# A change to a kernel

A Trainium2 kernel in raw Bass. Each change is traced through the code before it is run; then its result is given, and at the end why.

## The inputs

From the reference program:

~~~python
D_MODEL = 1024
BATCH = 1
SEQ = 1024
DEPTH = 1
CHUNK = 64
Q_BLOCK = 128
HEAD_DIM = 64
DA_HEADS = 4
DA_VDIM = 2 * HEAD_DIM
DA_QK_WIDTH = DA_HEADS * 2 * HEAD_DIM
DA_WIDTH = DA_HEADS * DA_VDIM
SB_HEADS = 8
SB_WIDTH = SB_HEADS * HEAD_DIM
MIX_WIDTH = DA_WIDTH + SB_WIDTH
IN_WIDTH = 2 * DA_QK_WIDTH + DA_WIDTH + 3 * SB_WIDTH
ROPE_THETA = 500000.0
ROPE_DIM = HEAD_DIM // 4
PEER_HEADS = 8
PEER_QDIM = 256
PEER_HALF = PEER_QDIM // 2
N_KEYS = 128
N_EXPERTS = N_KEYS * N_KEYS
PEER_TOPK = 16
PEER_TOKEN_BLOCK = 128
EPS = 1e-6
kernel_name = "hybrid_diffattn_stickbreaking_peer"
_drawn_inputs = setup_inputs
def setup_inputs(seed: int = 0) -> dict:
    key = jax.random.key(seed)
    ks = jax.random.split(key, 12)
    f32 = jnp.float32
    nrm = lambda k, shp, sc: jax.random.normal(k, shp, f32) * sc
    return {
        "x": nrm(ks[0], (BATCH, SEQ, D_MODEL), 1.0),
        "norm1_g": 1.0 + nrm(ks[1], (DEPTH, D_MODEL), 0.02),
        "w_in": nrm(ks[2], (DEPTH, D_MODEL, IN_WIDTH), D_MODEL ** -0.5),
        "da_qk_norm_g": 1.0 + nrm(ks[3], (DEPTH, 2, HEAD_DIM), 0.02),
        "da_lambda": nrm(ks[4], (DEPTH, 4, HEAD_DIM), 0.1),
        "da_subln_g": 1.0 + nrm(ks[5], (DEPTH, DA_VDIM), 0.02),
        "w_out": nrm(ks[6], (DEPTH, MIX_WIDTH, D_MODEL), MIX_WIDTH ** -0.5),
        "norm2_g": 1.0 + nrm(ks[7], (DEPTH, D_MODEL), 0.02),
        "peer_wq": nrm(ks[8], (DEPTH, D_MODEL, PEER_HEADS * PEER_QDIM), D_MODEL ** -0.5),
        "peer_keys": nrm(ks[9], (DEPTH, PEER_HEADS, 2, N_KEYS, PEER_HALF), PEER_HALF ** -0.5),
        "peer_u": nrm(ks[10], (DEPTH, N_EXPERTS, D_MODEL), D_MODEL ** -0.5),
        "peer_v": nrm(ks[11], (DEPTH, N_EXPERTS, D_MODEL), PEER_HEADS ** -0.5),
    }
def setup_inputs(seed=0):
    import zlib
    import numpy as np
    out = dict(_drawn_inputs(seed))
    spreads = {}
    factors = {'da_lambda': 126.824, 'da_subln_g': 2.898, 'norm2_g': 4.259}
    for name, (base, spread) in spreads.items():
        noise = np.random.default_rng([zlib.crc32(name.encode()), seed]).standard_normal(out[name].shape)
        drawn = base * np.exp(spread * noise) if base else spread * noise
        out[name] = __import__('jax').numpy.asarray(drawn.astype(out[name].dtype))
    for name, factor in factors.items():
        out[name] = (out[name] * factor).astype(out[name].dtype)
    return out
~~~

## The kernel

This version passes the check below. Parts that the changes do not touch are left out, as marked.

~~~python
import concourse.bass as bass
from concourse import mybir
from contextlib import ExitStack
F = mybir.dt.float32
R = mybir.dt.float32r
U32 = mybir.dt.uint32
ACT = mybir.ActivationFunctionType
ALU = mybir.AluOpType
AX = mybir.AxisListType
P = 128
T = 1024
D = 1024
C = D // P
TB = T // P
HALF = 512
PEER_HEADS = 8
# ... lines 17 to 23 stand in the diff
    G = 6
    ITEMS = 8
    HD = 64
    NH = HALF // HD
    ROT = HD // 4 // 2
    with ExitStack() as c:
        def sb(name, shape, dt=F):
            return c.enter_context(nc.sbuf_tensor(name, shape, dt))
        def sem(name):
            return c.enter_context(nc.semaphore(name))
# ... lines 34 to 86 left out
        def _(sp):
# ... lines 88 to 105 left out
            sp.dma_start(gain[:, :], norm_g_d.unsqueeze(0).to_broadcast([P, D])).then_inc(small_in, 16)
            sp.dma_start(qk_gain[:, :, :], qk_g_d.unsqueeze(0).to_broadcast([P, 2, HD])).then_inc(small_in, 16)
# ... lines 108 to 149 left out
        def _(act):
# ... lines 151 to 162 left out
            for tb in range(TB + 1):
                if tb < TB:
# ... lines 165 to 167 left out
                    act.activation(spare[:, :, :].rearrange("p a b -> p (a b)"), x[:, tb % 4], ACT.Square,
                                   accum_out=ss[:, tb:tb + 1]).then_inc(ss_ok, 1)
# ... lines 170 to 174 left out
            for g in range(G):
                for k in range(ITEMS):
# ... lines 177 to 183 left out
                    else:
                        slot = out_slot(stored)
                        act.wait_ge(pr_ok, n + 1)
                        act.activation(slot, pr_ps[:, n % 4], ACT.Copy,
                                       scale=HD ** -0.5 if g == 3 else 1.0).then_inc(st_ok, 1)
# ... lines 189 to 200 left out
        def _(dve):
# ... lines 202 to 219 left out
            for g in range(2):
# ... lines 221 to 228 left out
                flat = qk[:, g].rearrange("p b (h d) -> p (b h) d", d=HD)
# ... lines 230 to 297 left out
def route(nc, a_hi, a_lo, x_first, ident, x_d, w_out_d, norm_g_d, wq_d, keysT_d, h_d, score_d):
# ... lines 299 to 301 left out
    with ExitStack() as c:
        def sb(name, shape, dt=F):
            return c.enter_context(nc.sbuf_tensor(name, shape, dt))
        def sem(name):
            return c.enter_context(nc.semaphore(name))
# ... lines 307 to 310 left out
        xs = sb("xs", [P, 2, D])
# ... lines 312 to 328 left out
        added = sem("h_added")
# ... lines 330 to 344 left out
        def _(sp):
            def load_w(g):
                src = w_out_d[:, g * HALF:(g + 1) * HALF] if g < 2 else wq_d[:, (g - 2) * HALF:(g - 1) * HALF]
                if g:
                    sp.wait_ge(w_lo_ok, 4 * g)
                sp.dma_start(w_raw[:, :, :], src.rearrange("(c p) n -> p c n", p=P)).then_inc(w_in, 16)
            load_w(0)
            sp.dma_start(h[:, :, :], x_d.rearrange("(b p) n -> p b n", p=P)).then_inc(x_in, 16)
            sp.dma_start(gain[:, :], norm_g_d.unsqueeze(0).to_broadcast([P, D])).then_inc(small_in, 16)
# ... lines 354 to 356 left out
            for tb in range(TB):
                sp.wait_ge(added, TB + tb + 1)
# ... lines 359 to 373 left out
        def _(pool):
            pool.memset(neg_half[:, :], -0.5).then_inc(const_ok, 1)
            pool.wait_ge(const_ok, 1)
            def split_low(g):
                for part in range(4):
                    s = slice(2 * part, 2 * part + 2)
                    pool.wait_ge(w_hi_ok, g + 1)
                    pool.tensor_tensor(w_lo[:, g % 2, s], w_raw[:, s], w_hi[:, g % 2, s].bitcast(F),
                                       ALU.subtract).then_inc(w_lo_ok, 1)
# ... lines 383 to 393 left out
        def _(act):
            def split_high(g):
# ... lines 396 to 398 left out
                act.activation(w_hi[:, g % 2], w_raw[:, :, :], ACT.Copy).then_inc(w_hi_ok, 1)
            def squares(tb):
                act.wait_ge(added, TB + tb + 1)
                if tb >= 2:
                    act.wait_ge(tr_ok, tb - 1)
                act.activation(xs[:, tb % 2], h[:, tb], ACT.Square,
                               accum_out=ss[:, tb:tb + 1]).then_inc(ss_ok, 1)
            def take_block(tb):
                act.wait_ge(tr_ok, tb + 1)
                act.activation(a_hi[:, :, tb * P:(tb + 1) * P], tr_ps[:, :, :], ACT.Copy).then_inc(hi_ok, 1)
# ... lines 409 to 417 left out
            for n in range(SCORED):
# ... lines 419 to 421 left out
                act.activation(qT[:, n % 2], pr_ps[:, n % 4], ACT.Copy).then_inc(q_ok, 1)
# ... lines 423 to 425 left out
        def _(dve):
            def add(g, tb):
# ... lines 428 to 430 left out
                dve.tensor_tensor(h[:, tb, s], h[:, tb, s], pr_ps[:, n % 4], ALU.add).then_inc(added, 1)
            def mean(tb):
                dve.wait_ge(ss_ok, tb + 1)
                dve.tensor_scalar(ss[:, tb:tb + 1], ss[:, tb:tb + 1], 1.0 / D, EPS, ALU.mult,
# ... lines 435 to 441 stand in the diff
                dve.wait_ge(hi_ok, tb + 1)
                s = slice(tb * P, (tb + 1) * P)
                dve.tensor_tensor(a_lo[:, :, s], tr_ps[:, :, :], a_hi[:, :, s].bitcast(F),
                                  ALU.subtract).then_inc(lo_ok, 1)
            dve.wait_ge(x_in, 16)
            for tb in range(TB):
                add(0, tb)
# ... lines 449 to 463 left out
        def _(pe):
            def out_item(g, tb):
                n = ITEMS * g + tb
                if n >= 4:
                    pe.wait_ge(added, n - 3)
                rows = slice(tb * P, (tb + 1) * P)
                passes = [(a[:, ch, rows], w[:, g % 2, ch]) for ch in range(C)
# ... lines 471 to 473 left out
                last.then_inc(pr_ok, 1)
            def turn(tb):
                pe.wait_ge(xs_ok, tb + 1)
# ... lines 477 to 483 stand in the diff
                g, k = 2 + n // ITEMS, n % ITEMS
                if n >= 4:
                    pe.wait_ge(q_ok, n - 3)
                wide = slice((k % 2) * HALF, (k % 2) * HALF + HALF)
                cols = slice(k // 2 * P, k // 2 * P + P)
                passes = [(w[:, g % 2, ch, cols], a[:, ch, wide]) for ch in range(C)
# ... lines 490 to 517 left out
def hidden(nc, x_hi, x_lo, x_first, iota, iota16, ident, uT_d, u_d, score_d, hid_d, gate_d, pick_v, pick_act,
           blocks=TB):
    H = PEER_HEADS
    SLOTS = 16
    TOK = P // SLOTS
    BATCH = TOK // 2
    STAGE = 64
    PER = STAGE // TOK
# ... lines 526 to 537 stand in the diff
        stage = sb("stage", [P, 2, NK, STAGE])
        row_hot = sb("row_hot", [P, 2, BATCH, NK], R)
        col_hot = sb("col_hot", [P, 2, BATCH, NK])
        col_hi = sb("col_hi", [P, 2, BATCH, NK], R)
        col_lo = sb("col_lo", [P, 2, BATCH, NK], R)
        score = sb("score", [P, 2 * H, NK])
        cand = score.rearrange("p (h x) (y b) -> p h (x y) b", x=2, b=K)
        top = sb("top", [P, H, 2, K])
        top_ix = sb("top_ix", [P, H, 2, K], U32)
        top_ixf = sb("top_ixf", [P, H, 2, K])
# ... lines 548 to 554 stand in the diff
        row_t = sb("row_t", [P, P])
        col_t = sb("col_t", [P, P])
# ... lines 557 to 571 stand in the diff
        hid_ok = sem("hid_ok")
        hid_out = [sem("hid_out0"), sem("hid_out1")]
        col_ok = sem("col_ok")
        col_hi_ok = sem("col_hi_ok")
        col_lo_ok = sem("col_lo_ok")
        gate_mm = sem("gate_mm")
        gate_ok = sem("gate_ok")
        stage_out = [sem("stage_out0"), sem("stage_out1")]
        ranked = sem("ranked")
        looked = sem("looked")
# ... lines 582 to 727 stand in the diff
            def keys_first_values(tb):
                reached(score_in, 16 * (tb + 1))
                for h, half in streams:
                    last = dve.max(top[:, h, half, 0:8], score[:, 2 * h + half])
                last.then_inc(ranked, 1)
            def keys_first_indices(tb):
                reached(ranked, RANKS * tb + 1)
                for h, half in streams:
                    last = dve.max_index(top_ix[:, h, half, 0:8], top[:, h, half, 0:8], score[:, 2 * h + half])
# ... lines 737 to 753 left out
            def pair_sums(tb):
                reached(ranked, RANKS * tb + 5)
                dve.tensor_copy(top_ixf[:, :, :, :], top_ix[:, :, :, :])
                dve.tensor_tensor(cand[:, :, :, :], top[:, :, 0].unsqueeze(3).to_broadcast([P, H, K, K]),
                                  top[:, :, 1].unsqueeze(2).to_broadcast([P, H, K, K]),
                                  ALU.add).then_inc(ranked, 1)
# ... lines 760 to 776 left out
            def pairs_second(tb):
# ... lines 778 to 780 left out
                last.then_inc(tables, 1)
                dve.wait_ge(tables, TABLES * tb + 1)
                dve.tensor_tensor(share[:, :, :], best[:, :, :],
                                  best[:, :, 0:1].to_broadcast([P, H, K]), ALU.subtract).then_inc(ranked, 1)
# ... lines 785 to 792 left out
            def sum_shares(tb):
# ... lines 794 to 796 left out
                dve.tensor_reduce(total[:, 0], share[:, :, :], AX.X, ALU.add).then_inc(ranked, 1)
                dve.wait_ge(ranked, RANKS * tb + 13)
                dve.reciprocal(total[:, 1], total[:, 0]).then_inc(looked, 1)
                dve.wait_ge(looked, LOOKS * tb + 1)
                dve.tensor_tensor(share[:, :, :], share[:, :, :],
                                  total[:, 1].unsqueeze(2).to_broadcast([P, H, K]), ALU.mult)
            def look_up(tb, half):
                n = LOOKS * tb + 1 + 3 * half
                dve.wait_ge(looked, n)
                dve.tensor_tensor(cand[:, :, :, :], pick_partf[:, half].unsqueeze(3).to_broadcast([P, H, K, K]),
                                  iota16[:, :].unsqueeze(1).unsqueeze(1).to_broadcast([P, H, K, K]),
                                  ALU.is_equal).then_inc(looked, 1)
                dve.wait_ge(looked, n + 1)
                dve.tensor_tensor(cand[:, :, :, :], cand[:, :, :, :],
                                  top_ixf[:, :, half].unsqueeze(2).to_broadcast([P, H, K, K]),
                                  ALU.mult).then_inc(looked, 1)
# ... lines 813 to 823 stand in the diff
                dve.wait_ge(tables, TABLES * tb + 2)
                dve.tensor_tensor(g_lo[:, :], turn_ps[:, 2], g_hi[:, :].bitcast(F),
                                  ALU.subtract).then_inc(tables, 1)
                dve.wait_ge(tables, TABLES * tb + 3)
            def rank(tb, s):
# ... lines 829 to 853 left out
                    look_up(tb, 0)
                if s == 13:
# ... lines 856 to 902 stand in the diff
                pe.wait_ge(looked, LOOKS * (tb + 1))
# ... lines 904 to 943 stand in the diff
    HD = 64
    units = [(h, i) for h in range(HEADS_A) for i in range(TB)]
# ... lines 946 to 948 left out
    SCALE = HD ** -0.5
    LAMBDA_INIT = 0.8 - 0.6
    PER = 4
# ... lines 952 to 958 left out
    with ExitStack() as c:
        def sb(name, shape, dt=F):
            return c.enter_context(nc.sbuf_tensor(name, shape, dt))
        def sem(name):
            return c.enter_context(nc.semaphore(name))
# ... lines 964 to 1035 left out
        def _(sp):
# ... lines 1037 to 1042 left out
            sp.dma_start(lam[:, :, :], lam_d.unsqueeze(0).to_broadcast([P, 4, HD])).then_inc(small_in, 16)
            sp.dma_start(sub_g[:, :], sub_g_d.unsqueeze(0).to_broadcast([P, P])).then_inc(small_in, 16)
            load_pair(1)
            sp.dma_start(v[:, :, :], v_d.rearrange("(b p) n -> p b n", p=P)).then_inc(v_in, 16)
# ... lines 1047 to 1064 left out
        def _(act):
            def exps(u):
                h, i = units[u]
                for part in range(2):
# ... lines 1069 to 1072 left out
                    act.activation(prob[:, u % 3, part, 0:(i + 1) * P], s_ps[:, m % 2, 0:(i + 1) * P], ACT.Exp,
                                   scale=SCALE, bias=npeak[:, m % 4:m % 4 + 1],
                                   accum_out=zsum[:, u % 4, part:part + 1]).then_inc(p_ok, 1)
# ... lines 1076 to 1131 left out
        def _(dve):
# ... lines 1133 to 1238 left out
            def mix_low_b(k):
# ... lines 1240 to 1243 left out
                dve.tensor_tensor(mix_lo[rows, 4 + h // 2, s], o_half(k)[rows, :],
                                  mix_hi[rows, 4 + h // 2, s].bitcast(F), ALU.subtract).then_inc(lob_ok, 1)
# ... lines 1246 to 1253 left out
        def _(pe):
# ... lines 1255 to 1260 left out
            def scores_a(u):
                h, i = units[u]
                for part in range(2):
# ... lines 1264 to 1268 left out
                    scores(s_ps[:, m % 2], slice(part * HD, part * HD + HD), h % 2, i, mask_da).then_inc(s_ok, 1)
# ... lines 1270 to 1345 left out
                if n >= 2:
                    values_b(n - 2)
def weigh(nc, v_d, hid_d, gate_d, h_d, pick_v, pick_act, out_d):
# ... lines 1349 to 1355 stand in the diff
    with ExitStack() as c:
        def sb(name, shape, dt=F):
            return c.enter_context(nc.sbuf_tensor(name, shape, dt))
        def sem(name):
            return c.enter_context(nc.semaphore(name))
        acc = sb("acc", [P, TB, D])
        v_raw = sb("v_raw", [P, 2, J, D])
        v_hi = sb("v_hi", [P, 2, J, D], R)
        v_lo = sb("v_lo", [P, 2, J, D], R)
        act_in = sb("act_in", [P, 2, J, TD])
# ... lines 1366 to 1373 stand in the diff
        a_in = [sem("a_in0"), sem("a_in1")]
        gated = sem("gated")
        v_hi_ok = sem("v_hi_ok")
        v_lo_ok = sem("v_lo_ok")
        a_hi_ok = sem("act_hi_ok")
        a_lo_ok = sem("act_lo_ok")
        part_ok = sem("part_ok")
# ... lines 1381 to 1387 stand in the diff
        def _(sp):
            def load(p, s, first):
                g = 2 * p + s
                cols = bass.ds(J * g, J)
                if not first:
                    sp.wait_ge(a_lo_ok, g - 1)
                sp.dma_start(act_in[:, s], hid_d[cols].rearrange("j i t -> i j t")).then_inc(a_in[s], 16)
                sp.dma_start(gate_in[:, s], gate_d[:, :, cols, :].rearrange("q i j t -> i q j t"))\
                    .then_inc(a_in[s], 16)
                if not first:
                    sp.wait_ge(v_lo_ok, g - 1)
                sp.dma_start(v_raw[:, s], v_d[cols].rearrange("j i d -> i j d")).then_inc(v_in[s], 16)
            load(0, 0, True)
            load(0, 1, True)
            sp.dma_start(acc[:, :, :], h_d.rearrange("(b p) d -> p b d", p=P)).then_inc(h_in, 16)
# ... lines 1403 to 1413 stand in the diff
        def _(act):
            def high(p, s, first):
                g = 2 * p + s
                act.wait_ge(v_in[s], 16 * p + 16)
                if not first:
                    act.wait_ge(part_ok, DENSE * (g - 1))
                act.activation(v_hi[:, s], v_raw[:, s], ACT.Copy).then_inc(v_hi_ok, 1)
                act.wait_ge(gated, g + 1)
                act.activation(a_hi[:, s], act_in[:, s], ACT.Copy).then_inc(a_hi_ok, 1)
# ... lines 1423 to 1428 left out
        def _(pool):
            def low(p, s):
                g = 2 * p + s
                pool.wait_ge(pick_ok, g + 1)
                pool.wait_ge(v_hi_ok, g + 1)
                pool.tensor_tensor(v_lo[:, s], v_raw[:, s], v_hi[:, s].bitcast(F),
                                   ALU.subtract).then_inc(v_lo_ok, 1)
                pool.wait_ge(a_hi_ok, g + 1)
# ... lines 1437 to 1445 stand in the diff
        @block.vector
        def _(dve):
            def gates(p, s):
                dve.wait_ge(a_in[s], 32 * p + 32)
                a = act_in[:, s].rearrange("p j (q t) -> p j q t", t=STAGE)
                dve.tensor_tensor(a, a, gate_in[:, s].rearrange("p q j t -> p j q t"),
                                  ALU.mult).then_inc(gated, 1)
# ... lines 1453 to 1481 stand in the diff
            hand_out(0, 1)
            gates(0, 0)
            dve.wait_ge(h_in, 16)
            body(0, True, False)
            with dve.Fori(1, PAIRS - 1) as p:
                body(p, False, False)
            body(PAIRS - 1, False, True)
        @block.tensor
        def _(pe):
            def group(p, s, first):
# ... lines 1492 to 1494 left out
                for tb in range(DENSE):
                    if tb >= BANKS:
                        pe.wait_ge(added, DENSE * g + tb - BANKS + 1)
                    elif not first:
                        before = tb + BANKS if tb + BANKS < DENSE else tb
                        pe.wait_ge(added, DENSE * (g - 1) + before + 1)
# ... lines 1501 to 1513 left out
def load_constants(nc, pairs):
    with ExitStack() as c:
        const_in = c.enter_context(nc.semaphore("const_in"))
# ... lines 1517 to 1522 left out
def layer(nc, x, norm1_g, w_in, qk_norm_g, lam, subln_g, w_out, norm2_g, wq, keysT, uT, u, v, ident_d, iota_d,
          mask_da_d, mask_sb_d, cos_d, sin_d, out):
    def dram(name, shape):
        return nc.dram_tensor(name, shape, F, kind="Internal").ap()
    qT_d = dram("qT_d", [8, P, T])
    kT_d = dram("kT_d", [8, P, T])
    val_d = dram("val_d", [T, D])
    h_d = dram("h_d", [T, D])
    score_d = dram("score_d", [TB, P, 2 * PEER_HEADS * NK])
# ... lines 1532 to 1539 stand in the diff
            side_hi = sb("side_hi", [P, C, T], R)
            side_lo = sb("side_lo", [P, C, T], R)
            ident = sb("ident", [P, P])
            iota = sb("iota", [P, NK])
# ... lines 1544 to 1550 stand in the diff
        weigh(nc, v, hid_d, gate_d, h_d, pick_v, pick_act, out)
def kernel(x, norm1_g, w_in, da_qk_norm_g, da_lambda, da_subln_g, w_out, norm2_g, peer_wq, peer_keys,
           peer_u, peer_v):
# ... lines 1554 to 1593 left out
~~~

## The check

Each version is built for the chip and then run in the instruction-level simulator with its race detector on. The run must end, and the outputs must be finite and agree with the reference within bounds. A version can fail by a data race, a semaphore race, a deadlock, NaN or inf, wrong values, a read of memory that it has not written, or a refusal by the build. The simulator fills memory that was never written with NaN and refuses most reads of bytes that still belong to an earlier tile. The race detector takes semaphore waits and drains, with what follows from them, as order. Queue order serves between TensorE's matmuls and transposes, except in the row-tile case below; on another engine it does not order a compute instruction's write after an earlier compute instruction's read, whatever the distance. It also counts as data races, when nothing orders them, two engines on one PSUM bank and 32-partition quadrant, reads included; two matmuls from different row tiles of one tiling mode into one bank and quadrant; and two Pool instructions in which different Q7 cores both read or both write the same 16 partitions, the cores being counted from each operand's start partition. A wait on an engine's compute instruction covers its earlier compute instructions. Most reads of SBUF or PSUM bytes last written under another tensor's name are refused, padding included.

## Change 1, to the kernel above

~~~diff
--- before.py
+++ after.py
@@ -17,7 +17,8 @@
 K = 16
 NK = 128
 PICKS = PEER_HEADS * K
-TD = T - P
+GB = 2
+TD = T - GB * P
 LOW = -3.0e38
 EPS = 1e-6
 def project(nc, a_hi, a_lo, ident, cos_d, sin_d, x_d, norm_g_d, w_d, qk_g_d, qT_d, kT_d, v_d):
@@ -435,7 +436,7 @@
                                   ALU.add).then_inc(var_ok, 1)
             def scale(tb):
                 dve.wait_ge(rstd_ok, tb + 1)
-                dve.scalar_tensor_tensor(out=x_first[:, :] if tb == 0 else xs[:, tb % 2], in0=h[:, tb],
+                dve.scalar_tensor_tensor(out=x_first[:, tb] if tb < GB else xs[:, tb % 2], in0=h[:, tb],
                                          scalar=rstd[:, tb:tb + 1], in1=gain[:, :], op0=ALU.mult,
                                          op1=ALU.mult).then_inc(xs_ok, 1)
             def low(tb):
@@ -477,7 +478,7 @@
                 if tb >= 1:
                     pe.wait_ge(lo_ok, tb)
                 for ch in range(C):
-                    src = x_first if tb == 0 else xs[:, tb % 2]
+                    src = x_first[:, tb] if tb < GB else xs[:, tb % 2]
                     last = pe.transpose(tr_ps[:, ch], src[:, ch * P:(ch + 1) * P], ident[:, :])
                 last.then_inc(tr_ok, 1)
             def query_item(n):
@@ -526,12 +527,13 @@
     RANKS = 13
     LOOKS = 7
     W = TD // 2
+    NO_GATES = GB * SLOTS
     with ExitStack() as c:
         def sb(name, shape, dt=F):
             return c.enter_context(nc.sbuf_tensor(name, shape, dt))
         def sem(name):
             return c.enter_context(nc.semaphore(name))
-        u_raw = sb("u_raw", [P, 2, C, P])
+        u_raw = sb("u_raw", [P, C, P])
         u_hi = sb("u_hi", [P, 2, C, P], R)
         u_lo = sb("u_lo", [P, 2, C, P], R)
         hid = sb("hid", [P, 2, TD])
@@ -548,7 +550,7 @@
         best = sb("best", [P, H, K])
         pick = sb("pick", [P, H, K], U32)
         pick_part = sb("pick_part", [P, 2, H, K], U32)
-        pick_partf = sb("pick_partf", [P, 2, H, K])
+        pick_partf = top.rearrange("p h c k -> p c h k")
         expert = sb("expert", [P, 2, H, K])
         share = sb("share", [P, H, K])
         total = sb("total", [P, 2, H])
@@ -557,15 +559,15 @@
         g_hi = sb("g_hi", [P, P], R)
         g_lo = sb("g_lo", [P, P])
         tick = sb("tick", [P, 1])
-        pick_u = sb("pick_u", [P, PICKS], U32)
-        pick_share = sb("pick_share", [P, PICKS])
-        pick_now = sb("pick_now", [P, 2], U32)
-        found = sb("found", [P, 2, D])
+        pick_u = sb("pick_u", [P, GB, PICKS], U32)
+        pick_share = sb("pick_share", [P, GB, PICKS])
+        pick_now = sb("pick_now", [P, GB], U32)
+        found = sb("found", [P, GB, D])
         hid_ps = c.enter_context(nc.psum_tensor("hid_ps", [P, 2, 2, HALF], F))
         gate_ps = c.enter_context(nc.psum_tensor("gate_ps", [P, TOK, NK], F))
         turn_ps = c.enter_context(nc.psum_tensor("turn_ps", [P, 4, P], F))
         score_in = sem("score_in")
-        u_in = [sem("u_in0"), sem("u_in1")]
+        u_in = sem("u_in")
         u_hi_ok = sem("u_hi_ok")
         u_lo_ok = sem("u_lo_ok")
         hid_mm = sem("hid_mm")
@@ -582,146 +584,168 @@
         exped = sem("exped")
         turned = sem("turned")
         tables = sem("tables")
-        pick_ok = sem("pick_ok")
+        pick_ok = [sem("pick_ok0"), sem("pick_ok1")]
         found_in = [sem("found_in0"), sem("found_in1")]
-        dotted = sem("dotted")
+        dotted = [sem("dotted0"), sem("dotted1")]
         pick_gelu = sem("pick_gelu")
         block = c.enter_context(nc.Block())
         @block.sync
         def _(sp):
-            def load_u(j, s):
-                sp.dma_start(u_raw[:, s],
-                             uT_d[bass.ds(j, 1)].rearrange("o p c i -> p (o c) i")).then_inc(u_in[s], 16)
+            def load_u(j):
+                sp.dma_start(u_raw[:, :, :], uT_d[bass.ds(j, 1)].rearrange("o p c i -> p (o c) i"))\
+                    .then_inc(u_in, 16)
             def load_scores(tb):
                 sp.dma_start(score[:, :, :],
                              score_d[bass.ds(tb, 1)].rearrange("o t (h n) -> t (o h) n", n=NK))\
                     .then_inc(score_in, 16)
-            def body(tb, first, ahead, last):
+            def body(tb, first, second, ahead, last):
                 for s in range(SLOTS):
                     j = tb * SLOTS + s
                     if not (last and s >= SLOTS - 2):
-                        sp.wait_ge(u_lo_ok, j + 1)
-                        load_u(j + 2, s % 2)
-                    if first and s == 6:
+                        sp.wait_ge(u_lo_ok, j + 2)
+                        load_u(j + 2)
+                    if first and s == 7:
                         sp.wait_ge(looked, LOOKS)
                         load_scores(1)
-                    if s == (15 if first else 14) and ahead:
+                    if second and s == 1:
+                        sp.wait_ge(looked, LOOKS * 2)
+                        load_scores(2)
+                    if s == (15 if second else 14) and ahead and not first:
                         sp.wait_ge(looked, LOOKS * (tb + 2))
                         load_scores(tb + 2)
                     sp.wait_ge(hid_ok, j + 1)
                     sp.dma_start(hid_d[bass.ds(j, 1)].rearrange("o i t -> i (o t)"),
                                  hid[:, s % 2]).then_inc(hid_out[s % 2], 16)
-                    if not first and s % PER == PER - 1:
-                        sp.wait_ge(gate_ok, j - SLOTS + 1)
-                        sp.dma_start(gate_d[bass.ds(2 * tb - 2 + s // PER, 1)].rearrange("o i j t -> i (o j) t"),
+                    if not (first or second) and s % PER == PER - 1:
+                        sp.wait_ge(gate_ok, j - NO_GATES + 1)
+                        sp.dma_start(gate_d[bass.ds(2 * (tb - GB) + s // PER, 1)].rearrange("o i j t -> i (o j) t"),
                                      stage[:, s // PER]).then_inc(stage_out[s // PER], 16)
             load_scores(0)
-            load_u(0, 0)
-            load_u(1, 1)
-            body(0, True, True, False)
-            with sp.Fori(1, blocks - 2) as tb:
-                body(tb, False, True, False)
-            body(blocks - 2, False, False, False)
-            body(blocks - 1, False, False, True)
+            load_u(0)
+            sp.wait_ge(u_lo_ok, 1)
+            load_u(1)
+            body(0, True, False, True, False)
+            body(1, False, True, True, False)
+            with sp.Fori(2, blocks - 2) as tb:
+                body(tb, False, False, True, False)
+            body(blocks - 2, False, False, False, False)
+            body(blocks - 1, False, False, False, True)
             for s in range(2):
                 sp.wait_ge(hid_out[s], 16 * blocks * SLOTS // 2)
-                sp.wait_ge(stage_out[s], 16 * (blocks - 1))
+                sp.wait_ge(stage_out[s], 16 * (blocks - GB))
         @block.scalar
         def _(act):
             def exponents(tb):
                 act.wait_ge(ranked, RANKS * tb + 10)
                 act.activation(share[:, :, :], share[:, :, :], ACT.Exp).then_inc(exped, 1)
             def round_u(j, s, first):
-                act.wait_ge(u_in[s], 8 * (j - s) + 16)
+                act.wait_ge(u_in, 16 * (j + 1))
                 if not first:
                     act.wait_ge(hid_mm, j - 1)
-                act.activation(u_hi[:, s], u_raw[:, s], ACT.Copy).then_inc(u_hi_ok, 1)
-            def body(tb, first, second, last):
+                act.activation(u_hi[:, s], u_raw[:, :, :], ACT.Copy).then_inc(u_hi_ok, 1)
+            def col_high(j, s, first):
+                for b in range(2):
+                    act.wait_ge(col_ok, 2 * j + b + 1)
+                    if not first:
+                        act.wait_ge(gate_mm, j)
+                    for i in range(BATCH):
+                        t = s * TOK + BATCH * b + i
+                        last = act.activation(col_hi[:, b, i], col_hot[:, b, i], ACT.Copy,
+                                              scale=g_hi[:, t:t + 1].bitcast(F))
+                    last.then_inc(col_hi_ok, 1)
+            def body(tb, phase, last):
                 for s in range(SLOTS):
                     j = tb * SLOTS + s
                     if not (last and s == SLOTS - 1):
-                        round_u(j + 1, (s + 1) % 2, first and s == 0)
-                    if not (first and s < 2):
+                        round_u(j + 1, (s + 1) % 2, phase == 0 and s == 0)
+                    if phase == 0 and s == 6:
+                        exponents(0)
+                    if s == (15 if phase == 0 else 10) and not last:
+                        exponents(tb + 1)
+                    if phase >= GB:
+                        col_high(j - NO_GATES, s, phase == GB and s == 0)
+                    if not (phase == 0 and s < 2):
                         act.wait_ge(hid_out[s % 2], 8 * (j - s % 2))
                     act.wait_ge(hid_mm, j + 1)
                     act.activation(hid[:, s % 2].rearrange("p (h n) -> p h n", h=2),
                                    hid_ps[:, s % 2, :, 0:W], ACT.Gelu).then_inc(hid_ok, 1)
-                    if first and s == 5:
-                        exponents(0)
-                    if s == (13 if first else 10) and not last:
-                        exponents(tb + 1)
-                    if first:
+                    if phase < GB:
                         continue
-                    if not second and s % PER == 0:
-                        act.wait_ge(stage_out[s // PER], 16 * (tb - 1))
-                    act.wait_ge(gate_mm, j - SLOTS + 1)
+                    if phase > GB and s % PER == 0:
+                        act.wait_ge(stage_out[s // PER], 16 * (tb - GB))
+                    act.wait_ge(gate_mm, j - NO_GATES + 1)
                     t0 = (s % PER) * TOK
                     act.activation(stage[:, s // PER, :, t0:t0 + TOK].rearrange("p j t -> p t j"),
                                    gate_ps[:, :, :], ACT.Copy).then_inc(gate_ok, 1)
             round_u(0, 0, True)
-            body(0, True, False, False)
-            body(1, False, True, False)
-            with act.Fori(2, blocks - 1) as tb:
-                body(tb, False, False, False)
-            body(blocks - 1, False, False, True)
-            act.wait_ge(dotted, SLOTS * blocks)
-            act.activation(pick_act[:, :], pick_act[:, :], ACT.Gelu).then_inc(pick_gelu, 1)
+            for tb in range(GB + 1):
+                body(tb, tb, False)
+            with act.Fori(GB + 1, blocks - 1) as tb:
+                body(tb, GB + 1, False)
+            body(blocks - 1, GB + 1, True)
+            for g in range(GB):
+                act.wait_ge(dotted[g], PICKS)
+            act.activation(pick_act[:, :, :], pick_act[:, :, :], ACT.Gelu).then_inc(pick_gelu, 1)
         @block.gpsimd
         def _(pool):
-            def gather(s):
-                pool.indirect_dma_start(found[:, s % 2], None, u_d,
-                                        bass.IndirectOffsetOnAxis(ap=pick_now[:, s % 2:s % 2 + 1], axis=0))\
-                    .then_inc(found_in[s % 2], 16)
-            def body(tb, first, second):
+            def low_u(j, s):
+                pool.wait_ge(u_hi_ok, j + 1)
+                pool.tensor_tensor(u_lo[:, s % 2], u_raw[:, :, :], u_hi[:, s % 2].bitcast(F),
+                                   ALU.subtract).then_inc(u_lo_ok, 1)
+            def gather(g):
+                pool.indirect_dma_start(found[:, g], None, u_d,
+                                        bass.IndirectOffsetOnAxis(ap=pick_now[:, g:g + 1], axis=0))\
+                    .then_inc(found_in[g], 16)
+            def gathers(g, n, past):
+                for k in (n, n + 1):
+                    if 0 <= k < past:
+                        pool.wait_ge(pick_ok[g], k + 1)
+                        gather(g)
+            def body(tb, phase, last):
                 for s in range(SLOTS):
                     j = tb * SLOTS + s
-                    pool.wait_ge(u_hi_ok, j + 1)
-                    pool.tensor_tensor(u_lo[:, s % 2], u_raw[:, s % 2], u_hi[:, s % 2].bitcast(F),
-                                       ALU.subtract).then_inc(u_lo_ok, 1)
-                    if first:
-                        for n in (2 * (s - 7), 2 * (s - 7) + 1):
-                            if 0 <= n < SLOTS:
-                                pool.wait_ge(pick_ok, n + 1)
-                                gather(n)
-                        continue
-                    for b in range(2):
-                        t0 = s * TOK + BATCH * b
-                        pool.wait_ge(col_ok, 2 * (j - SLOTS) + b + 1)
-                        if not (second and s == 0):
-                            pool.wait_ge(gate_mm, j - SLOTS)
-                        if b == 1:
-                            pool.wait_ge(pick_ok, j + 1)
-                        pool.tensor_tensor(col_lo[:, b], col_hot[:, b],
-                                           g_lo[:, t0:t0 + BATCH].unsqueeze(2).to_broadcast([P, BATCH, NK]),
-                                           ALU.mult).then_inc(col_lo_ok, 1)
-                    gather(s)
-            body(0, True, False)
-            body(1, False, True)
-            with pool.Fori(2, blocks) as tb:
-                body(tb, False, False)
+                    if not (last and s == SLOTS - 1):
+                        low_u(j + 1, s + 1)
+                    if phase == 0:
+                        gathers(0, 2 * (s - 7), SLOTS)
+                    elif phase == 1:
+                        gathers(0, j, j + 1)
+                        gathers(1, 2 * s, NO_GATES)
+                    else:
+                        for b in range(2):
+                            t0 = s * TOK + BATCH * b
+                            pool.wait_ge(col_ok, 2 * (j - NO_GATES) + b + 1)
+                            if not (phase == GB and s == 0):
+                                pool.wait_ge(gate_mm, j - NO_GATES)
+                            pool.wait_ge(pick_ok[b], j + 1)
+                            pool.tensor_tensor(col_lo[:, b], col_hot[:, b],
+                                               g_lo[:, t0:t0 + BATCH].unsqueeze(2).to_broadcast([P, BATCH, NK]),
+                                               ALU.mult).then_inc(col_lo_ok, 1)
+                            gather(b)
+            low_u(0, 0)
+            for tb in range(GB + 1):
+                body(tb, tb, False)
+            with pool.Fori(GB + 1, blocks - 1) as tb:
+                body(tb, GB + 1, False)
+            body(blocks - 1, GB + 1, True)
         @block.vector
         def _(dve):
             streams = [(h, half) for h in range(H) for half in range(2)]
             wide = iota[:, :].unsqueeze(1).to_broadcast([P, BATCH, NK])
-            def one_hots(tb, s, second):
-                j = (tb - 1) * SLOTS + s
+            def one_hots(tb, s, first):
+                j = (tb - GB) * SLOTS + s
                 for b in range(2):
                     t0 = s * TOK + BATCH * b
-                    if not (second and s == 0):
+                    if not first:
                         dve.wait_ge(gate_mm, j)
                         dve.wait_ge(col_lo_ok, 2 * j - 1 + b)
+                        dve.wait_ge(col_hi_ok, 2 * j - 1 + b)
                     dve.tensor_tensor(row_hot[:, b], wide,
                                       row_t[:, t0:t0 + BATCH].unsqueeze(2).to_broadcast([P, BATCH, NK]),
                                       ALU.is_equal)
                     dve.tensor_tensor(col_hot[:, b], wide,
                                       col_t[:, t0:t0 + BATCH].unsqueeze(2).to_broadcast([P, BATCH, NK]),
                                       ALU.is_equal).then_inc(col_ok, 1)
-                for b in range(2):
-                    t0 = s * TOK + BATCH * b
-                    dve.wait_ge(col_ok, 2 * j + b + 1)
-                    dve.tensor_tensor(col_hi[:, b], col_hot[:, b],
-                                      g_hi[:, t0:t0 + BATCH].bitcast(F).unsqueeze(2)
-                                      .to_broadcast([P, BATCH, NK]), ALU.mult).then_inc(col_hi_ok, 1)
             def reached(semaphore, value):
                 dve.wait_ge(semaphore, value)
                 dve.memset(tick[:, :], 0.0)
@@ -813,11 +837,11 @@
                 dve.wait_ge(looked, n + 2)
                 dve.tensor_reduce(expert[:, half], cand[:, :, :, :], AX.X, ALU.add).then_inc(looked, 1)
             TABLES = 3
-            def read_tables(tb, second):
-                dve.wait_ge(turned, tb)
-                if not second:
-                    dve.wait_ge(col_hi_ok, 2 * SLOTS * (tb - 1))
-                    dve.wait_ge(col_lo_ok, 2 * SLOTS * (tb - 1))
+            def read_tables(tb, first):
+                dve.wait_ge(turned, tb - GB + 1)
+                if not first:
+                    dve.wait_ge(col_hi_ok, 2 * SLOTS * (tb - GB))
+                    dve.wait_ge(col_lo_ok, 2 * SLOTS * (tb - GB))
                 dve.tensor_copy(row_t[:, :], turn_ps[:, 0])
                 dve.tensor_copy(col_t[:, :], turn_ps[:, 1])
                 dve.tensor_copy(g_hi[:, :], turn_ps[:, 2]).then_inc(tables, 1)
@@ -856,47 +880,56 @@
                     look_up(tb, 1)
             def flat(t):
                 return t.rearrange("p h k -> p (h k)")
-            def keep_picks():
-                dve.wait_ge(looked, LOOKS)
-                dve.scalar_tensor_tensor(out=pick_u[:, :], in0=flat(expert[:, 0]), scalar=float(NK),
+            def keep_picks(g):
+                dve.wait_ge(looked, LOOKS * (g + 1))
+                dve.scalar_tensor_tensor(out=pick_u[:, g], in0=flat(expert[:, 0]), scalar=float(NK),
                                          in1=flat(expert[:, 1]), op0=ALU.mult, op1=ALU.add)
-                dve.scalar_tensor_tensor(out=pick_v[:, :], in0=flat(expert[:, 1]), scalar=float(NK),
+                dve.scalar_tensor_tensor(out=pick_v[:, g], in0=flat(expert[:, 1]), scalar=float(NK),
                                          in1=flat(expert[:, 0]), op0=ALU.mult, op1=ALU.add)
-                dve.tensor_copy(pick_share[:, :], flat(share[:, :, :])).then_inc(tables, 1)
-                dve.wait_ge(tables, 2)
-                for n in range(2):
-                    dve.tensor_copy(pick_now[:, n:n + 1], pick_u[:, n:n + 1]).then_inc(pick_ok, 1)
+                dve.tensor_copy(pick_share[:, g], flat(share[:, :, :])).then_inc(tables, 1)
+                dve.wait_ge(tables, TABLES * g + 2)
+                dve.tensor_copy(pick_now[:, g:g + 1], pick_u[:, g, 0:1]).then_inc(pick_ok[g], 1)
                 dve.memset(tick[:, :], 0.0).then_inc(tables, 1)
-                dve.wait_ge(tables, 3)
-            def dot(n, s, last):
-                dve.wait_ge(found_in[s % 2], 8 * (n - s % 2) + 16)
-                dve.scalar_tensor_tensor(out=found[:, s % 2], in0=found[:, s % 2], scalar=1.0, in1=x_first[:, :],
+                dve.wait_ge(tables, TABLES * g + 3)
+            def dot(g, n, last):
+                dve.wait_ge(found_in[g], 16 * (n + 1))
+                dve.scalar_tensor_tensor(out=found[:, g], in0=found[:, g], scalar=1.0, in1=x_first[:, g],
                                          op0=ALU.mult, op1=ALU.mult,
-                                         accum_out=pick_act[:, bass.ds(n, 1)]).then_inc(dotted, 1)
+                                         accum_out=pick_act[:, g, bass.ds(n, 1)]).then_inc(dotted[g], 1)
                 if not last:
-                    dve.wait_ge(dotted, n + 1)
-                    dve.tensor_copy(pick_now[:, s % 2:s % 2 + 1], pick_u[:, bass.ds(n + 2, 1)]).then_inc(pick_ok, 1)
-            def body(tb, first, second, last):
+                    dve.wait_ge(dotted[g], n + 1)
+                    dve.tensor_copy(pick_now[:, g:g + 1], pick_u[:, g, bass.ds(n + 1, 1)]).then_inc(pick_ok[g], 1)
+            def body(tb, phase, last):
                 for s in range(SLOTS):
-                    if not first:
-                        one_hots(tb, s, second)
-                    if not (first and s == 0):
-                        dot(tb * SLOTS + s - 1, s - 1, last and s == SLOTS - 1)
+                    j = tb * SLOTS + s
+                    if phase == 1 and s:
+                        dot(1, 2 * s - 1, False)
+                    if phase >= GB:
+                        one_hots(tb, s, phase == GB and s == 0)
+                    if not (phase == 0 and s == 0):
+                        dot(0, j - 1, False)
                     if not last:
                         rank(tb + 1, s)
-                if not last:
-                    read_tables(tb + 1, first)
+                    if phase == 1:
+                        dot(1, 2 * s, False)
+                    if phase >= GB:
+                        dot(1, j - 1, False)
+                if phase == 0:
+                    keep_picks(1)
+                elif not last:
+                    read_tables(tb + 1, phase == 1)
             for s in range(SLOTS):
                 rank(0, s)
-            keep_picks()
-            body(0, True, False, False)
-            body(1, False, True, False)
-            with dve.Fori(2, blocks - 1) as tb:
-                body(tb, False, False, False)
-            body(blocks - 1, False, False, True)
-            dot(blocks * SLOTS - 1, SLOTS - 1, True)
+            keep_picks(0)
+            for tb in range(GB + 1):
+                body(tb, tb, False)
+            with dve.Fori(GB + 1, blocks - 1) as tb:
+                body(tb, GB + 1, False)
+            body(blocks - 1, GB + 1, True)
+            for g in range(GB):
+                dot(g, PICKS - 1, True)
             dve.wait_ge(pick_gelu, 1)
-            dve.tensor_tensor(pick_act[:, :], pick_act[:, :], pick_share[:, :], ALU.mult)
+            dve.tensor_tensor(pick_act[:, :, :], pick_act[:, :, :], pick_share[:, :, :], ALU.mult)
         @block.tensor
         def _(pe):
             def turn(tb):
@@ -904,40 +937,40 @@
                 for n, src in enumerate((expert[:, 0], expert[:, 1], share[:, :, :])):
                     last = pe.transpose(turn_ps[:, n], src.rearrange("p h k -> p (h k)"), ident[:, :])
                 last.then_inc(turned, 1)
-            def body(tb, first, second, last):
+            def body(tb, phase, last):
                 for s in range(SLOTS):
                     j = tb * SLOTS + s
                     pe.wait_ge(u_lo_ok, j + 1)
-                    if not (first and s < 2):
+                    if not (phase == 0 and s < 2):
                         pe.wait_ge(hid_ok, j - 1)
                     n = 0
                     for ch in range(C):
                         for w, x in ((u_hi, x_hi), (u_hi, x_lo), (u_lo, x_hi)):
                             for half in range(2):
                                 mm = pe.matmul(hid_ps[:, s % 2, half, 0:W], w[:, s % 2, ch],
-                                               x[:, ch, P + half * W:P + (half + 1) * W],
+                                               x[:, ch, GB * P + half * W:GB * P + (half + 1) * W],
                                                start=n == 0, stop=n == 3 * C - 1)
                             n += 1
                     mm.then_inc(hid_mm, 1)
-                    if s == (15 if first else 14) and not last:
+                    if s == (15 if phase == 1 else 14) and phase and not last:
                         turn(tb + 1)
-                    if first:
+                    if phase < GB:
                         continue
-                    if not (second and s == 0):
-                        pe.wait_ge(gate_ok, j - SLOTS)
+                    if not (phase == GB and s == 0):
+                        pe.wait_ge(gate_ok, j - NO_GATES)
                     for t in range(TOK):
                         b, i = t // BATCH, t % BATCH
                         if i == 0:
-                            pe.wait_ge(col_hi_ok, 2 * (j - SLOTS) + b + 1)
-                            pe.wait_ge(col_lo_ok, 2 * (j - SLOTS) + b + 1)
+                            pe.wait_ge(col_hi_ok, 2 * (j - NO_GATES) + b + 1)
+                            pe.wait_ge(col_lo_ok, 2 * (j - NO_GATES) + b + 1)
                         pe.matmul(gate_ps[:, t], row_hot[:, b, i], col_hi[:, b, i], start=True, stop=False)
                         mm = pe.matmul(gate_ps[:, t], row_hot[:, b, i], col_lo[:, b, i], start=False, stop=True)
                     mm.then_inc(gate_mm, 1)
-            body(0, True, False, False)
-            body(1, False, True, False)
-            with pe.Fori(2, blocks - 1) as tb:
-                body(tb, False, False, False)
-            body(blocks - 1, False, False, True)
+            for tb in range(GB + 1):
+                body(tb, tb, False)
+            with pe.Fori(GB + 1, blocks - 1) as tb:
+                body(tb, GB + 1, False)
+            body(blocks - 1, GB + 1, True)
 def attend(nc, ident, mask_da_d, mask_sb_d, mix_hi, mix_lo, lam_d, sub_g_d, qT_d, kT_d, v_d):
     HEADS_A = 4
     HEADS_B = 8
@@ -1349,7 +1382,7 @@
     J = 2
     STAGE = 64
     GROUPS = NK // J
-    DENSE = TB - 1
+    DENSE = TB - GB
     PICK = PICKS // GROUPS
     PAIRS = GROUPS // 2
     BANKS = 4
@@ -1366,8 +1399,8 @@
         gate_in = sb("gate_in", [P, 2, TD // STAGE, J, STAGE])
         a_hi = sb("act_hi", [P, 2, J, TD], R)
         a_lo = sb("act_lo", [P, 2, J, TD], R)
-        pick_now = sb("pick_now4", [P, 2, PICK], U32)
-        found = sb("found4", [P, 2, PICK, D])
+        pick_now = sb("pick_now4", [P, 2, GB, PICK], U32)
+        found = sb("found4", [P, 2, GB, PICK, D])
         part = c.enter_context(nc.psum_tensor("part", [P, BANKS, D], F))
         h_in = sem("h_in")
         v_in = [sem("v_in0"), sem("v_in1")]
@@ -1381,7 +1414,7 @@
         added = sem("acc_added")
         pick_ok = sem("pick_ok4")
         found_in = [sem("found4_in0"), sem("found4_in1")]
-        picked = sem("picked")
+        picked = [sem("picked0"), sem("picked1")]
         out_ok = sem("out_ok")
         block = c.enter_context(nc.Block())
         @block.sync
@@ -1403,11 +1436,11 @@
             with sp.Fori(1, PAIRS) as p:
                 load(p, 0, False)
                 load(p, 1, False)
-            for tb in list(range(1, TB)) + [0]:
-                if tb:
-                    sp.wait_ge(added, DENSE * (GROUPS - 1) + tb)
+            for tb in list(range(GB, TB)) + list(range(GB)):
+                if tb >= GB:
+                    sp.wait_ge(added, DENSE * (GROUPS - 1) + tb - GB + 1)
                 else:
-                    sp.wait_ge(picked, PICKS)
+                    sp.wait_ge(picked[tb], PICKS)
                 sp.dma_start(out_d[tb * P:(tb + 1) * P, :], acc[:, tb]).then_inc(out_ok, 16)
             sp.wait_ge(out_ok, 16 * TB)
         @block.scalar
@@ -1437,9 +1470,10 @@
                 pool.tensor_tensor(a_lo[:, s], act_in[:, s], a_hi[:, s].bitcast(F),
                                    ALU.subtract).then_inc(a_lo_ok, 1)
                 for n in range(PICK):
-                    pool.indirect_dma_start(found[:, s, n], None, v_d.rearrange("j i d -> (j i) d"),
-                                            bass.IndirectOffsetOnAxis(ap=pick_now[:, s, n:n + 1], axis=0))\
-                        .then_inc(found_in[s], 16)
+                    for b in range(GB):
+                        pool.indirect_dma_start(found[:, s, b, n], None, v_d.rearrange("j i d -> (j i) d"),
+                                                bass.IndirectOffsetOnAxis(ap=pick_now[:, s, b, n:n + 1], axis=0))\
+                            .then_inc(found_in[s], 16)
             with pool.Fori(0, PAIRS) as p:
                 low(p, 0)
                 low(p, 1)
@@ -1453,29 +1487,33 @@
             def adds(g, first, last):
                 for n in range(first, last):
                     dve.wait_ge(part_ok, DENSE * g + n + 1)
-                    dve.tensor_tensor(acc[:, 1 + n], acc[:, 1 + n], part[:, n % BANKS], ALU.add).then_inc(added, 1)
+                    dve.tensor_tensor(acc[:, GB + n], acc[:, GB + n], part[:, n % BANKS], ALU.add).then_inc(added, 1)
             def add_pick(p, s, n, first):
                 k = PICK * (2 * p + s) + n
-                dve.wait_ge(found_in[s], 16 * PICK * (p + 1))
-                if not first:
-                    dve.wait_ge(picked, k)
-                dve.scalar_tensor_tensor(out=acc[:, 0], in0=found[:, s, n], scalar=pick_act[:, bass.ds(k, 1)],
-                                         in1=acc[:, 0], op0=ALU.mult, op1=ALU.add).then_inc(picked, 1)
+                dve.wait_ge(found_in[s], 16 * GB * PICK * (p + 1))
+                for b in range(GB):
+                    if not first:
+                        dve.wait_ge(picked[b], k)
+                    dve.scalar_tensor_tensor(out=acc[:, b], in0=found[:, s, b, n],
+                                             scalar=pick_act[:, b, bass.ds(k, 1)], in1=acc[:, b],
+                                             op0=ALU.mult, op1=ALU.add).then_inc(picked[b], 1)
             def hand_out(p, s):
                 if not (isinstance(p, int) and p == 0):
-                    dve.wait_ge(picked, PICK * (2 * p + s - 1))
-                dve.tensor_copy(pick_now[:, s], pick_v[:, bass.ds(PICK * (2 * p + s), PICK)]).then_inc(pick_ok, 1)
+                    for b in range(GB):
+                        dve.wait_ge(picked[b], PICK * (2 * p + s - 1))
+                dve.tensor_copy(pick_now[:, s], pick_v[:, :, bass.ds(PICK * (2 * p + s), PICK)])\
+                    .then_inc(pick_ok, 1)
             def body(p, first, last):
                 for s in range(2):
                     g = 2 * p + s
                     adds(g, 0, 2)
                     if not (last and s == 1):
                         gates(p + s, 1 - s)
-                    adds(g, 2, 4)
+                    adds(g, 2, 3)
                     add_pick(p, s, 0, first and s == 0)
-                    adds(g, 4, 6)
+                    adds(g, 3, 5)
                     add_pick(p, s, 1, False)
-                    adds(g, 6, DENSE)
+                    adds(g, 5, DENSE)
                     if not last:
                         hand_out(p + 1, s)
             hand_out(0, 0)
@@ -1532,8 +1570,8 @@
     hid_d = dram("hid_d", [NK, P, TD])
     gate_d = dram("gate_d", [TD // 64, P, NK, 64])
     with ExitStack() as outer:
-        pick_v = outer.enter_context(nc.sbuf_tensor("pick_v", [P, PICKS], U32))
-        pick_act = outer.enter_context(nc.sbuf_tensor("pick_act", [P, PICKS], F))
+        pick_v = outer.enter_context(nc.sbuf_tensor("pick_v", [P, GB, PICKS], U32))
+        pick_act = outer.enter_context(nc.sbuf_tensor("pick_act", [P, GB, PICKS], F))
         with ExitStack() as c:
             def sb(name, shape, dt=F):
                 return c.enter_context(nc.sbuf_tensor(name, shape, dt))
@@ -1544,7 +1582,7 @@
             load_constants(nc, [(ident, ident_d), (iota, iota_d)])
             project(nc, side_hi, side_lo, ident, cos_d, sin_d, x, norm1_g, w_in, qk_norm_g, qT_d, kT_d, val_d)
             attend(nc, ident, mask_da_d, mask_sb_d, side_hi, side_lo, lam, subln_g, qT_d, kT_d, val_d)
-            x_first = sb("x_first", [P, D])
+            x_first = sb("x_first", [P, GB, D])
             route(nc, side_hi, side_lo, x_first, ident, x, w_out, norm2_g, wq, keysT, h_d, score_d)
             hidden(nc, side_hi, side_lo, x_first, iota, iota[:, 0:K], ident, uT, u, score_d, hid_d, gate_d,
                    pick_v, pick_act)
~~~

### Trace

1. Hunks in diff order.
- Constants: `GB = 2`, TD 896 -> 768.
- `route`: `x_first[:, tb]` takes blocks 0 and 1; later blocks use `xs`.
- `hidden` buffers: `u_raw` loses its second slot, `pick_partf` becomes a view of `top`, and `pick_u`, `pick_share`, `pick_now`, `found` are sized by GB. `u_in` becomes one semaphore; `pick_ok` and `dotted` become pairs.
- SP: single-slot `load_u` behind `u_lo_ok`; score loads move.
- ACT: `col_hi` moves here from DVE; `exponents` moves ahead of the GELU, and in phase 0 to s == 6 and s == 15.
- Pool: `low_u(j + 1)` leads each trip; gathers run per block g.
- DVE: `keep_picks(g)`, `dot(g, n)`, `read_tables`. PE: columns start at GB*P, and `turn` starts with block 2.
- `weigh`: DENSE 6, two picked blocks, `picked[b]`.
- `layer`: `pick_v`, `pick_act` and `x_first` gain a GB dimension.

2. Does `hidden` still fit? The enclosing tensors take: sides 65536, ident and iota 1024, picks 2048, `x_first` 8192, which is 76800. Inside: u buffers 4096+8192+8192, `hid` 6144, `stage` 65536, four hot buffers 16384, `score` 8192, three top buffers 3072, best and pick 1024, `pick_part` 1024, `expert` 1024, `share` 512, `total` 64, four tables 2048, `tick` 4, `pick_u` and `pick_share` 2048, `pick_now` 8, `found` 8192. That is 135756, or 212556 in all, against about 208 KiB. The old sizes differ by -4096 (`x_first`), +4096 (`u_raw`), -1024, +1024 (`pick_partf`), +1024 (`hid`), -1024, net zero, so the footprint equals the fitting one. For `route`, 5 KiB is added and several allocations are left out, so no total can be formed.

3. Is `route` ordered? `scale(0)` and `scale(1)` write `x_first[:, 0]` and `[:, 1]`, and `turn` reads the same slices behind `pe.wait_ge(xs_ok, tb + 1)`. `squares(2)` reuses `xs[:, 0]` behind `tr_ok` 1, which follows `squares(0)` through the norm chain. These rows are written before any read.

4. Does the `top` alias clash? `pair_sums` reads `top` and increments `ranked`; the fractions are written later in the ranked chain (those lines are left out). The next write, `keys_first_values(tb + 1)`, waits for `score_in`. SP issues that load only after `looked` reaches LOOKS*(tb+1), which covers both `look_up` reads. The view has three free dimensions, so the DVE operand stays within a 4-D form.

5. Table counts: `pairs_second` posts 3tb+1. `keep_picks(0)` gives 2 and 3, `keep_picks(1)` gives 5 and 6, and `read_tables(2)` gives 8 and 9. `turned` is 1 for block 2 and 6 for block 7, which matches `tb - GB + 1`. Before `read_tables(3)` overwrites `g_hi`, `col_hi_ok` 32 covers ACT's reads. The counts agree.

6. Phase 0 chain for u. Initially SP issues `load_u(0)`, then `load_u(1)` after `u_lo_ok` 1. In trip s it waits `u_lo_ok >= j + 2` and then loads j+2. Pool's trip s starts with `low_u(j + 1)`, bringing `u_lo_ok` to j+2. ACT's trip s starts with `round_u(j + 1)`, which waits for `u_in` at 16*(j+2), the load issued in SP's trip j-1. Trips 0 to 6 need nothing from DVE except `exponents(0)` at s == 6, and the preamble `rank(0, s)` feeds that.

7. Trip 7: does the score load deadlock? SP needs `u_lo_ok` 9, posted by Pool's `low_u(8)` at the head of its trip 7, before its gathers. `looked` 7 comes from `rank(0)`. The load goes out, `rank(1, 0)` proceeds, and `dot(0, 0)` at DVE s=1 lets Pool's gather k=1 go. No cycle there.

8. Gather counts. `keep_picks(0)` gives `pick_ok[0]` = 1 (the old code gave 2), and `dot(0, n)` makes it n+2. Phase 0 calls `gathers(0, 2 * (s - 7), SLOTS)`, waiting `pick_ok[g] >= k + 1`. At Pool s=12, k=11 needs 12, from `dot(0, 10)` at DVE s=11. At Pool s=13, k=13 needs 14, from `dot(0, 12)`, which DVE issues at s=13, after `rank(1, 12)`.

9. What does `rank(1, 12)` or an earlier trip need? Most of `rank` is left out, but `look_up(tb, 0)` stands before `if s == 13:`, whose body is `look_up(tb, 1)`. The second look-up waits for `looked` 7tb+4, which only the first can bring about, so the first is due no later than s=12. It waits for `looked` 7tb+1, posted by the reciprocal of `total`, after `sum_shares` reduces `share`. That sum needs the exponentials ACT writes into `share` and signals by `exped`; its exact wait is in the omitted lines 794 to 796. So DVE cannot reach s=13 of body 0 before ACT runs `exponents(1)`.

10. When does ACT run `exponents(1)`? The code is `if s == (15 if phase == 0 else 10) and not last: exponents(tb + 1)`, and it follows `round_u(j + 1, ...)` in the same trip. At s=15 that is `round_u(16)`, which waits `u_in >= 272`, the seventeenth load. `load_u(16)` is SP's trip 14, behind `sp.wait_ge(u_lo_ok, 16)`. The sixteenth increment is `low_u(15)`, the head of Pool's trip 14.

11. Could Pool reach trip 14 by another path? Its trip 13 issues `low_u(14)` (`u_lo_ok` 15), then `gathers(0, 12, 16)`. For k=13 it waits `pick_ok[0] >= 14`. Only `keep_picks(0)` and `dot(0, n)` raise that semaphore, so it stays at 13 or less until DVE s=13. A sum placed in an earlier rank trip would stop Pool no later than this.

12. The cycle: Pool (s=13) waits for DVE's `dot(0, 12)`; DVE waits in `rank(1, <=12)` for `exped` 2; ACT (s=15) waits in `round_u(16)` for `u_in`; SP (s=14) waits for `u_lo_ok` 16 from Pool's trip 14. ACT does get as far as s=15: PE's item 14 needs only `u_lo_ok` 15, and its GELU follows. No timing breaks it. In the old code `exponents(1)` was at s == 13, after work that needed only `low_u(13)`, and k=13 needed only the dot at s=12. Both margins are gone.

13. Remaining places. The PE range 256 to 1024 in two halves of 384 is within a bank. Gate stores run over 2*(tb-2)+{0,1}, 0 to 11 of 12. The phase 1 dots for g=1 take n = 2s-1 and 2s up to 30, and body(2) continues with 31.

14. `weigh`: DENSE is 6, `adds` covers 0-2, 2-3, 3-5, 5-6, and `found_in` is 64 per pair step, from 2*2 DMAs of 16. `added` for output tb=2 is 6*63+1. No fault appears.

15. Weighing: the cycle in phase 0 of `hidden` is met on every schedule. It rests on printed waits plus one omitted wait that the use of `share` forces. The unformable `route` space total is only a possibility. The forecast is that the run stops in the first block of `hidden` with Pool, DVE, ACT and SP waiting on each other.

Verdict before the run: it deadlocks (chance of passing: 7 in 100).

### Result

The version deadlocked.

~~~text
DeadlockException: Deadlock detected!
simulate(): machine quiescent with 17 timeline(s) still parked — deadlock:
  core 0 I-10366: parked on SemWait { wait: SyncWait { sync_type: semaphore, id: 213, ant_name: Some("pick_ok0"), wait_mode: sem_ge_imm, wait_value: Some(13), wait_reg: None }, receive_overhead_ns: 8 }
  core 0 I-11914: parked on SemWait { wait: SyncWait { sync_type: semaphore, id: 210, ant_name: Some("exped"), wait_mode: sem_ge_imm, wait_value: Some(2), wait_reg: None }, receive_overhead_ns: 7 }
  core 0 I-14743: parked on SemWait { wait: SyncWait { sync_type: semaphore, id: 196, ant_name: Some("u_lo_ok"), wait_mode: sem_ge_imm, wait_value: Some(16), wait_reg: None }, receive_overhead_ns: 12 }
[cut]
~~~

## Trying a fix

Steps 9 to 12 found the cycle: `exped` 2 is `exponents(1)`, kept at s == 15, and `u_lo_ok` 16 guards `load_u(16)`. Pool is one gather earlier than step 12 says: `pick_ok0` 13 is k=12, owed by `dot(0, 11)`. The same slip stands in phase 1: `load_scores(2)` at s == 1 needs `low_u(18)`, behind `gathers(1, 0)`, whose k=1 needs `dot(1, 0)` after `rank(2, 0)`, which likely reads those scores.

~~~diff
--- before.py
+++ after.py
@@ -608,5 +608,5 @@
                         sp.wait_ge(looked, LOOKS)
                         load_scores(1)
-                    if second and s == 1:
+                    if second and s == 0:
                         sp.wait_ge(looked, LOOKS * 2)
                         load_scores(2)
@@ -661,5 +661,5 @@
                     if phase == 0 and s == 6:
                         exponents(0)
-                    if s == (15 if phase == 0 else 10) and not last:
+                    if s == (13 if phase == 0 else 10) and not last:
                         exponents(tb + 1)
                     if phase >= GB:
~~~

At s == 13 ACT needs only `round_u(14)`, hence `low_u(13)` at the head of Pool's trip 12, before the blocked gather; `exped` 2 then frees DVE. At s == 0 SP needs `u_lo_ok` 18, posted before `gathers(1, 0)`, and `looked` 14 still guards `score`. No count or space changes. The risks are the left-out steps of `rank`, above all whether `ranked` +10 comes by s=10 where ACT now runs `col_high` after `exponents`, and the unseen space of `route`. Chance of passing: 85 in 100.

The patched version passed the check.

The run confirms that the patched version ends with correct outputs; it was not run on a chip. Moving `exponents(1)` cures the reported cycle, and neither moved call adds a wait. The number 13 returns from the old code, but the call stays ahead of the GELU. "kept at s == 15" is inexact: the change moved it there from 13. The `load_scores(2)` hunk, like the forecast's doubt about `ranked`, rests on left-out lines of `rank`, and no run tested it alone.

## Why change 1 failed

The rule, from the code: a call that frees one engine may not stand behind a load that depends on that engine's later work. Before the change `exponents(1)` came at s == 13, which broke the circle. `keep_picks` also handed out two picks at the start, so each gather asked for a dot one trip older. That slack alone would not do with `exponents(1)` at s == 15: Pool would still stop in its trip 13, where k=13 would ask for `dot(0, 11)`, which follows `rank(1, 11)`.

The `load_scores(2)` hunk likely removes another cycle by the same rule; no run showed that fault.

A chip would hang too: the Trainium skill's page on debugging hangs lists unsatisfiable semaphore waits as a cause.

The trace in hindsight. The forecast was right; steps 8 to 11, which hold, led to it.

Step 12 is false in "Pool (s=13) waits for DVE's `dot(0, 12)`": Pool stops one gather earlier, at k=12, which needs `dot(0, 11)`. Step 11 examined only k=13, though its clause about an earlier sum covers this. Step 9 inferred the `exped` wait from left-out lines; the message confirms that DVE is parked on it, and the counts place it inside `rank(1, 11)`.

Step 13 did not test `load_scores(2)`, so the likely second cycle was missed. The byte sums recount correctly. The patched version passed, which closes the doubt about the space of `route`.

To carry over. When a change moves a call in a software pipeline, or takes away a buffer slot or a starting credit, follow each affected call through its queue neighbours to the exact count it needs. Then repeat this for the later waits in the changed phases, since the first cycle can hide another.
